# A change to a kernel

A Trainium2 kernel in raw Bass. Each change is traced through the code before it is run; then its result is given, and at the end why.

## The inputs

From the reference program:

~~~python
D_MODEL = 1024
BATCH = 1
SEQ = 2048
DEPTH = 1
DEC_BATCH = 1
DEC_SEQ = 64
PAST_LEN = 128
CHUNK = 64
EPS = 1e-6
NEG_INF = -1e30
MLA_HEADS = 8
MLA_NOPE = 64
MLA_ROPE = 32
MLA_V = 64
Q_LORA = 256
KV_LORA = 128
ROPE_BASE = 10000.0
MLA_SCALE = 1.0 / math.sqrt(MLA_NOPE + MLA_ROPE)
Q_BLOCK = 128
SWA_HEADS = 8
SWA_KV_HEADS = 2
SWA_GROUP = SWA_HEADS // SWA_KV_HEADS
SWA_HEAD_DIM = 64
WINDOW = 128
WIN_CHUNKS = WINDOW // CHUNK
SWA_SCALE = 1.0 / math.sqrt(SWA_HEAD_DIM)
N_BUCKETS = 32
MAX_DISTANCE = 128
D_FF = 2816
CONV_W = 3
MLA_WIDTH = MLA_HEADS * MLA_V
SWA_WIDTH = SWA_HEADS * SWA_HEAD_DIM
SWA_KV_WIDTH = SWA_KV_HEADS * SWA_HEAD_DIM
D_MIX = MLA_WIDTH + SWA_WIDTH
D_IN = Q_LORA + KV_LORA + MLA_ROPE + SWA_WIDTH + 2 * SWA_KV_WIDTH
IN_SPLIT_POINTS = (Q_LORA, Q_LORA + KV_LORA, Q_LORA + KV_LORA + MLA_ROPE,
                   Q_LORA + KV_LORA + MLA_ROPE + SWA_WIDTH,
                   Q_LORA + KV_LORA + MLA_ROPE + SWA_WIDTH + SWA_KV_WIDTH)
def setup_inputs(seed: int = 0) -> dict:
    key = jax.random.key(seed)
    ks = jax.random.split(key, 32)
    f32 = jnp.float32
    def nrm(k, shape, scale):
        return jax.random.normal(k, shape, f32) * scale
    def gain(k, n):
        return 1.0 + 0.05 * jax.random.normal(k, (DEPTH, n), f32)
    return {
        "x_prompt": nrm(ks[0], (BATCH, SEQ, D_MODEL), 1.0),
        "x_sample": nrm(ks[1], (DEC_BATCH, DEC_SEQ, D_MODEL), 1.0),
        "cache_mla_ckv": nrm(ks[2], (DEPTH, DEC_BATCH, PAST_LEN, KV_LORA), 1.0),
        "cache_mla_kpe": nrm(ks[3], (DEPTH, DEC_BATCH, PAST_LEN, MLA_ROPE), 1.0),
        "cache_swa_k": nrm(ks[4], (DEPTH, DEC_BATCH, WINDOW, SWA_KV_HEADS, SWA_HEAD_DIM), 1.0),
        "cache_swa_v": nrm(ks[5], (DEPTH, DEC_BATCH, WINDOW, SWA_KV_HEADS, SWA_HEAD_DIM), 1.0),
        "state_ffn_conv": nrm(ks[6], (DEPTH, DEC_BATCH, CONV_W - 1, 2 * D_FF), 1.0),
        "rel_bias": nrm(ks[7], (N_BUCKETS, SWA_HEADS), 0.2),
        "g_attn_pre": gain(ks[8], D_MODEL),
        "g_attn_post": gain(ks[9], D_MODEL),
        "g_ffn_pre": gain(ks[10], D_MODEL),
        "g_ffn_post": gain(ks[11], D_MODEL),
        "w_in": nrm(ks[12], (DEPTH, D_MODEL, D_IN), D_MODEL ** -0.5),
        "g_q": gain(ks[13], Q_LORA),
        "w_uq": nrm(ks[14], (DEPTH, Q_LORA, MLA_HEADS * (MLA_NOPE + MLA_ROPE)), Q_LORA ** -0.5),
        "g_kv": gain(ks[15], KV_LORA),
        "w_ukv": nrm(ks[16], (DEPTH, KV_LORA, MLA_HEADS * (MLA_NOPE + MLA_V)), KV_LORA ** -0.5),
        "swa_sinks": nrm(ks[17], (DEPTH, SWA_HEADS), 0.5),
        "w_out": nrm(ks[18], (DEPTH, D_MIX, D_MODEL), D_MIX ** -0.5),
        "w_up": nrm(ks[19], (DEPTH, D_MODEL, 2 * D_FF), D_MODEL ** -0.5),
        "conv_w": nrm(ks[20], (DEPTH, CONV_W, 2 * D_FF), CONV_W ** -0.5),
        "conv_b": nrm(ks[21], (DEPTH, 2 * D_FF), 0.01),
        "w_down": nrm(ks[22], (DEPTH, D_FF, D_MODEL), D_FF ** -0.5),
    }
def setup_inputs(seed=0):
    import zlib
    import numpy as np
    out = dict(_drawn_inputs(seed))
    spreads = {}
    factors = {'swa_sinks': 8.0, 'conv_b': 6.622}
    for name, (base, spread) in spreads.items():
        noise = np.random.default_rng([zlib.crc32(name.encode()), seed]).standard_normal(out[name].shape)
        drawn = base * np.exp(spread * noise) if base else spread * noise
        out[name] = __import__('jax').numpy.asarray(drawn.astype(out[name].dtype))
    for name, factor in factors.items():
        out[name] = (out[name] * factor).astype(out[name].dtype)
    return out
~~~

## The kernel

This version passes the check below. Parts that the changes do not touch are left out, as marked.

~~~python
from contextlib import ExitStack
import concourse.bass as bass
from concourse import mybir
ALU = mybir.AluOpType
ACT = mybir.ActivationFunctionType
F32 = mybir.dt.float32
F32R = mybir.dt.float32r
AX_X = mybir.AxisListType.X
P = 128
D_MODEL = 1024
SEQ = 2048
DEC = 64
# ... lines 13 to 33 left out
TOK = SEQ + DEC
KEYS = TOK + PAST
KD = D_MODEL // P
KF = D_FF // P
BLOCKS = 5
TB = 424
TL = TOK - (BLOCKS - 1) * TB
# ... lines 41 to 48 left out
        def sb(name, shape, dt=F32):
# ... lines 50 to 67 left out
        ones = sb("pi_ones", [P, P])
        ss = sb("pi_ss", [P, TB])
        rms = sb("pi_rms", [P, 2, TB])
        rstd = sb("pi_rstd", [P, 2, TB])
# ... lines 72 to 78 left out
        eps_col = sb("pi_eps", [P, 1])
# ... lines 80 to 123 left out
        sq_made = sem("pi_sq_made")
        sq_added = sem("pi_sq_added")
        summed = [sem("pi_summed0"), sem("pi_summed1"), sem("pi_summed2")]
        rms_made = [sem("pi_rms0"), sem("pi_rms1"), sem("pi_rms2")]
        rstd_made = [sem("pi_rstd0"), sem("pi_rstd1"), sem("pi_rstd2")]
# ... lines 129 to 153 left out
        def cols(b):
            return TB * b, TB if b < BLOCKS - 1 else TL
# ... lines 156 to 159 left out
        after = [[0, 1], [2, 3], [4], [5, 6], [7], [8, 9], [10, 11], [12, 13], [], []]
# ... lines 161 to 195 left out
            def load_x(b):
                sp.wait_ge(x_split, 8 * b)
                if b > 1:
                    sp.wait_ge(sq_made, 8 * (b - 1))
                else:
                    sp.wait_ge(first_sq, KD)
                sp.dma_start(x_raw[:, :, 0:TB], d["x"][:, :, TB * b:TB * (b + 1)]).then_inc(x_in, 16)
# ... lines 203 to 478 left out
            def invert(kind, b, n):
                dve.wait_ge(rms_made[kind], b + 1)
                dve.reciprocal(rstd[:, min(kind, 1), 0:n], rms[:, min(kind, 1), 0:n]).then_inc(rstd_made[kind], 1)
                dve.wait_ge(rstd_made[kind], b + 1)
# ... lines 483 to 711 left out
    def sb(name, shape, dt=F32):
# ... lines 713 to 719 left out
    bias = sb("wa_bias", [P, HEADS, W2])
# ... lines 721 to 750 left out
    normed = sem("wa_normed")
# ... lines 752 to 798 left out
        cols = bass.ds(t * P, P) if n == P else slice(SEQ, TOK)
# ... lines 800 to 909 left out
        walk(pool, nothing, scale, nothing, between=between)
# ... lines 911 to 1045 left out
    def sb(name, shape, dt=F32):
# ... lines 1047 to 1053 left out
    def sb(name, shape, dt=F32):
# ... lines 1055 to 1066 left out
    part, top, turned_top, sums, rec = own
# ... lines 1068 to 1085 left out
    normed = sem("la_normed")
    v_hi_made = sem("la_v_hi_made")
    v_split = sem("la_v_split")
    def cols(u):
        return (u * UQ, UQ) if u < 4 else (SEQ, DEC)
# ... lines 1091 to 1168 left out
    LAST = HEADS // 2 - 1
# ... lines 1170 to 1483 left out
        def invert(i, p, pos):
            n, a = cols(ORDER[pos])[1], place(p, pos)
            dve.wait_ge(moved[a], 80 * earlier_there(i, p, pos) + 32)
            dve.reciprocal(rec[0:n // CE, a], sums[0:n // CE, a]).then_inc(rec_done, 1)
# ... lines 1488 to 1523 left out
    ps = rooms.enter_context(nc.psum_tensor("at_ps", [P, 8, 512], F32))
# ... lines 1525 to 1547 left out
def mix_and_ffn(nc, d, mix, attend, old_sems):
    with ExitStack() as ctx:
        def sb(name, shape, dt=F32):
            return ctx.enter_context(nc.sbuf_tensor(name, shape, dt))
        def sem(name):
            return ctx.enter_context(nc.semaphore(name))
# ... lines 1554 to 1557 left out
        ones = sb("mf_ones", [P, P])
        conv_w = sb("mf_conv_w", [P, 3, 2 * KF])
        conv_b = sb("mf_conv_b", [P, 2 * KF])
        gains = sb("mf_gains", [P, 3, KD])
        eps_col = sb("mf_eps", [P, 1])
        ps = ctx.enter_context(nc.psum_tensor("mf_ps", [P, 8, 512], F32))
        KH = KD // 2
        SW = TOK // 4
        HB = SW // 2
        PRODUCTS = 7
        B11, T2, T3, T4, T1, B22, B21 = range(PRODUCTS)
        X_AT = {B11: ("area", 12288), T2: ("room", 0), T3: ("area", 14400), T4: ("area", 0), T1: ("area", 28824),
# ... lines 1570 to 1585 left out
        def rounded_part(at, n):
            with ExitStack() as below:
                if at:
                    below.enter_context(nc.sbuf_tensor(f"mf_below_{at}_{n}", [P, at], F32))
                return below.enter_context(nc.sbuf_tensor(f"mf_rounded_{at}_{n}", [P, n], F32R))
# ... lines 1591 to 1593 left out
        area = sb("mf_area", [P, AREA])
        def tiles_of(at, count, n, of=area):
# ... lines 1596 to 1600 left out
        def rounded_tiles(at, count, n, of=area):
# ... lines 1602 to 1607 left out
        yo = [tiles_of(19072, KD, TB), tiles_of(22464, KD, TB)]
        sq = tiles_of(25856, 2, TB)
        ss = [area[:, 27552:27552 + TB], area[:, 26704:26704 + TB]]
        rstd = [area[:, 28400:28400 + TB], area[:, 27128:27128 + TB]]
        rms = area[:, 27976:27976 + TB]
# ... lines 1613 to 1617 left out
        for i in range(PRODUCTS):
            of, at = homes[X_AT[i][0]], X_AT[i][1]
# ... lines 1620 to 1639 left out
        cv = [area[:, 19072:19072 + UW], area[:, 20132:20132 + UW]]
# ... lines 1641 to 1647 stand in the diff
        h_raw = [tiles_of(at, z - a, TB) for a, z, at in H_GROUPS]
# ... lines 1649 to 1667 left out
        xn_out = [sem("mf_xn_out0"), sem("mf_xn_out1")]
        yo_out = sem("mf_yo_out")
        late_in = [sem("mf_late_in0"), sem("mf_late_in1")]
        late_out = [sem("mf_late_out0"), sem("mf_late_out1")]
        chunk_done = sem("mf_chunk_done")
        evacuated = sem("mf_evacuated")
        sq_made = sem("mf_sq_made")
        sq_added = sem("mf_sq_added")
        summed = sem("mf_summed")
        rms_made = sem("mf_rms_made")
        rstd_made = sem("mf_rstd_made")
        x1_part = sem("mf_x1_part")
        x1_made = sem("mf_x1_made")
        xn_made = sem("mf_xn_made")
# ... lines 1682 to 1688 left out
        corner_kept = sem("mf_corner_kept")
        mixed = sem("mf_mixed")
# ... lines 1691 to 1707 left out
        LAST = BLOCKS - 1
        OC = KD * BLOCKS
        QUADS = 2 * KF
        DC = OC + PRODUCTS * QUADS
        UW_C = KD + 2 * QUADS
        def cols(b):
            return TB * b, TB if b < LAST else TL
        def product(q, i):
            return OC + PRODUCTS * q + i + 1
# ... lines 1717 to 1730 stand in the diff
        def square_place(what):
            return (sq_down[min(what[1], 1)] if what[0] == "down" else sq)[:, squares[what] % 2]
# ... lines 1733 to 1739 left out
        def corner(s):
            return (((slice(0, 2), slice(0, HB), slice(2, 2 + SW)),) if s == 0 else
# ... lines 1742 to 1751 stand in the diff
        def _(sp):
            sp.sem_clear(old_sems)
            attend["sync"](sp)
            sp.dma_start(eps_col[:], d["eps"]).then_inc(const_in, 16)
            sp.dma_start(gains[:], d["gains"]).then_inc(const_in, 16)
            def load_a(b):
                col, n = cols(b)
# ... lines 1759 to 1761 left out
            def load_x(b):
                col, n = cols(b)
                if b >= 2:
                    sp.wait_ge(xn_out[b % 2], 32 * (b // 2))
                sp.dma_start(xo[b % 2][:, :, 0:n], d["x"][:, :, col:col + n]).then_inc(x_in[b % 2], 16)
# ... lines 1767 to 1769 left out
            def keep_x1(c, part):
                col, n = cols(c)
                sp.wait_ge(x1_made, KD * c + KH * (part + 1))
                of = slice(KH * part, KH * (part + 1))
                sp.dma_start(d["x1_scr"][:, of, col:col + n], xo[c % 2][:, of, 0:n]).then_inc(x1_out[c % 2], 16)
            def keep_xn(c, part):
                col, n = cols(c)
                sp.wait_ge(xn_made, KD * c + KH * (part + 1))
                of = slice(KH * part, KH * (part + 1))
                sp.dma_start(d["xn_scr"][:, of, col:col + n], xo[c % 2][:, of, 0:n]).then_inc(xn_out[c % 2], 16)
            def load_left(s, i, x, part):
                of = slice(KH * part, KH * (part + 1))
                if s == 0:
                    sp.dma_start(x_raw[i], d["xn_scr"][:, of, 0:SW]).then_inc(xr_in[x], 16)
                else:
                    sp.dma_start(x_raw[i][:, :, 0:DEC], d["xn_scr"][:, of, SEQ:TOK]).then_inc(xr_in[x], 16)
                    sp.dma_start(x_raw[i][:, :, DEC:SW], d["xn_scr"][:, of, 2 * SW:3 * SW - DEC]).then_inc(xr_in[x], 16)
            def load_right(s, i, x, part):
                of = slice(KH * part, KH * (part + 1))
                at = SW if s == 0 else 3 * SW - DEC
                sp.dma_start(x_raw[i], d["xn_scr"][:, of, at:at + SW]).then_inc(xr_in[x], 16)
            def load_weights(q, x):
                tile = 2 * (q % KF) + (1 if x in (A21, A22) else 0)
                of = slice(0, KH) if x in (A11, A21) else slice(KH, KD)
# ... lines 1794 to 1799 left out
            def load_h(b, g):
                a, z, _ = H_GROUPS[g]
                col, n = cols(b)
                sp.dma_start(h_raw[g][:, :, 0:n], d["h_rows"][:, a:z, col:col + n]).then_inc(h_in[g], 16)
            load_x(0)
# ... lines 1805 to 1810 left out
            for b in range(1, LAST):
# ... lines 1812 to 1867 stand in the diff
                if s == 0:
                    sp.dma_start(d["h_scr"][f][:, 0:2 * SW], cv[1][:, 0:2 * SW]).then_inc(h_out, 16)
                else:
                    sp.dma_start(d["h_scr"][f][:, SEQ:TOK], cv[1][:, 0:DEC]).then_inc(h_out, 16)
                    sp.dma_start(d["h_scr"][f][:, 2 * SW:SEQ], cv[1][:, DEC + 2:2 * SW + 2]).then_inc(h_out, 16)
            for q in range(QUADS):
                nxt, turn, last = q + 2 < QUADS, q == KF - 1, q == QUADS - 1
# ... lines 1875 to 1890 stand in the diff
                if turn or last:
                    sp.wait_ge(chunk_done, product(q, 1))
                if turn:
                    load_right(1, T2, 2, 1)
# ... lines 1895 to 1910 left out
                if turn:
                    load_left(1, T4, 3, 1)
# ... lines 1913 to 1922 stand in the diff
                sp.wait_ge(chunk_done, product(q, 6))
                if nxt:
                    load_weights(q + 2, A12)
                if turn:
                    load_left(1, B21, 5, 1)
            def load_x1(b):
                col, n = cols(b)
                sp.wait_ge(y_made, KD * b) if b else sp.wait_ge(chunk_done, down_chunk(0, KD - 1, 0) + 1)
                sp.dma_start(x1d[:, :, 0:n], d["x1_scr"][:, :, col:col + n]).then_inc(x1_in, 16)
            def keep_y(b, part):
                col, n = cols(b)
                of = slice(KH * part, KH * (part + 1))
# ... lines 1935 to 1960 left out
            for j in range(0, KD, 2):
                col, n = cols(LAST)
# ... lines 1963 to 1968 left out
        def _(pool):
# ... lines 1970 to 1974 left out
            def add_square(what, kind, tile, n, first):
                i = squares[what]
                pool.wait_ge(sq_made, i + 1)
                if first:
                    pool.tensor_copy(ss[kind][:, 0:n], tile[:, 0:n]).then_inc(sq_added, 1)
                else:
                    pool.wait_ge(sq_added, i)
                    pool.tensor_tensor(ss[kind][:, 0:n], tile[:, 0:n], ss[kind][:, 0:n], ALU.add).then_inc(sq_added, 1)
            for b in range(BLOCKS):
                for j in range(KD):
# ... lines 1985 to 1998 stand in the diff
                        pool.wait_ge(summed, NORMS + b)
                    if b == LAST and j == KD - 1:
                        break
                    add_square(("down", b, j), 0, square_place(("down", b, j)), cols(b)[1], j == 0)
        @block.tensor
        def _(pe):
            attend["tensor"](pe)
            def out_chunk(b, j):
# ... lines 2007 to 2012 left out
                for k in range(KD):
                    if j == 0:
                        pe.wait_ge(att_split, KD * b + k + 1)
                    for m, (w, x) in enumerate(((hi, a_hi), (hi, a_lo), (lo, a_hi))):
                        mm = pe.matmul(acc[:, t % 2, 0:n], w[:, k], x[b % 2][:, k, 0:n],
                                       start=(k == 0 and m == 0), stop=(k == KD - 1 and m == 2))
                mm.then_inc(chunk_done, 1)
            def norm(idx, what, kind, n):
                pe.wait_ge(sq_added, squares[what] + 1)
                if idx:
                    pe.wait_ge(rms_made, idx)
# ... lines 2024 to 2036 stand in the diff
                for j in range(KD):
# ... lines 2038 to 2044 stand in the diff
                first, spare = (3, 0) if p else (0, 3)
                slots = (first, 1, 2, spare, 1, 2, first)
                for i in range(PRODUCTS):
                    if i in (0, 3):
                        pe.wait_ge(w_split, KD + 2 * q + (1 if i == 0 else 2))
# ... lines 2050 to 2062 stand in the diff
                        pe.wait_ge(mixed, 6 * q + 2)
# ... lines 2064 to 2066 left out
                    for k in range(KH):
                        if q % KF == 0:
                            pe.wait_ge(x_split, PRODUCTS * KH * s + KH * i + k + 1)
                        for m, (w, x) in enumerate(((hi, x_hi[i][k]), (hi, x_lo[i][:, k]), (lo, x_hi[i][k]))):
                            for e in range(2):
                                mm = pe.matmul(pair[slots[i]][:, e], w[:, k], x[:, e * HB:(e + 1) * HB],
# ... lines 2073 to 2082 stand in the diff
                n, t = cols(b)[1], KD * b + m
                c = 2 * KD * b + 2 * m + half
                pe.wait_ge(w_split, UW_C + c + 1)
                if half == 0:
                    pe.wait_ge(evacuated, OC + t - 1) if t >= 2 else pe.wait_ge(mixed, 6 * QUADS - 3)
                for k in range(HALF):
# ... lines 2089 to 2091 left out
                    for e, (w, x) in enumerate(((w_hi, h_hi), (w_hi, h_lo), (w_lo, h_hi))):
                        mm = pe.matmul(acc[:, t % 2, 0:n], w[:, half, k], x(b, kk)[:, 0:n],
# ... lines 2094 to 2111 left out
        def _(act):
# ... lines 2113 to 2123 left out
            def out_tile(b, j):
                n, t = cols(b)[1], KD * b + j
                act.wait_ge(chunk_done, t + 1)
                square(("out", b, j), acc[:, t % 2, 0:n]).then_inc(sq_made, 1)
                if b >= 2:
                    act.wait_ge(x1_made, KD * (b - 2) + j + 1)
                act.activation(yo[b % 2][:, j, 0:n], acc[:, t % 2, 0:n], ACT.Copy).then_inc(evacuated, 1)
            def invert(idx, n):
                act.wait_ge(summed, idx + 1)
                if idx:
                    act.wait_ge(rstd_made, idx)
                else:
# ... lines 2136 to 2146 stand in the diff
                square(("res", c, t), xo[c % 2][:, t, 0:n]).then_inc(sq_made, 1)
# ... lines 2148 to 2152 left out
            def up_weights(q, part):
# ... lines 2154 to 2157 left out
                elif q == 0:
# ... lines 2159 to 2165 stand in the diff
                else:
                    act.activation(a_hi_b[p], a_raw_b[p], ACT.Copy).then_inc(w_hi_made, 1)
            def x_round(s, i):
                left, right = 16 + 32 * s, 16 + 16 * s
                if i == B11:
                    act.wait_ge(xr_in[0], left)
                elif i == B22:
                    act.wait_ge(xr_in[4], right)
                elif i == B21:
                    act.wait_ge(xr_in[5], left)
                else:
                    act.wait_ge(t_made, 4 * s + {T2: 2, T3: 4, T4: 3, T1: 1}[i])
                if s:
                    act.wait_ge(chunk_done, product(KF - 1, i))
# ... lines 2180 to 2188 stand in the diff
                    act.activation(x_hi[i][k], x_raw[i][:, k], ACT.Copy).then_inc(x_hi_made, 1)
            for b in range(BLOCKS):
                for j in range(KD):
# ... lines 2192 to 2194 left out
                        out_weights(j + 2)
# ... lines 2196 to 2212 stand in the diff
                if q:
                    act.wait_ge(conv_part, 4 * q)
                for bank, of, to in corner(s):
# ... lines 2216 to 2218 left out
                    else:
                        op = act.activation(dst, pair[first][:, bank, of], ACT.Copy)
                op.then_inc(corner_kept, 1)
            def tap(q, g):
# ... lines 2223 to 2226 left out
                if g:
                    act.wait_ge(mixed, 6 * q + 5)
                    act.wait_ge(h_out, stores_of_h(q))
                else:
                    act.wait_ge(mixed, 6 * q + 6)
                    act.wait_ge(corner_kept, q + 1)
                    if q:
# ... lines 2234 to 2240 stand in the diff
                    act.activation(halo[:, tile], u[g][:, 2 * SW:2 * SW + 2], ACT.Copy)
# ... lines 2242 to 2247 left out
                act.activation(cv[g][:, 0:n], u[g][:, 2:2 + n], ACT.Identity, bias=conv_b[:, tile:tile + 1],
                               scale=conv_w[:, 2, tile:tile + 1]).then_inc(tap_made, 1)
# ... lines 2250 to 2253 left out
            def first_out(q):
                act.wait_ge(chunk_done, product(q, 0))
                if q:
# ... lines 2257 to 2272 stand in the diff
                if q:
                    gelu(q - 1)
# ... lines 2275 to 2281 stand in the diff
                if q + 1 < QUADS:
                    up_weights(q + 1, 0)
# ... lines 2284 to 2291 stand in the diff
                if q + 1 < QUADS:
# ... lines 2293 to 2351 left out
        def _(dve):
# ... lines 2353 to 2362 left out
            def invert(idx, kind, n):
                dve.wait_ge(rms_made, idx + 1)
                dve.reciprocal(rstd[kind][:, 0:n], rms[:, 0:n]).then_inc(rstd_made, 1)
                dve.wait_ge(rstd_made, idx + 1)
            def residual(c, j, yt, xt):
                n = cols(c)[1]
                dve.scalar_tensor_tensor(out=yt[:, 0:n], in0=yt[:, 0:n], scalar=gains[:, 0, j:j + 1], in1=rstd[0][:, 0:n],
                                         op0=ALU.mult, op1=ALU.mult).then_inc(x1_part, 1)
                dve.wait_ge(x1_part, KD * c + j + 1)
                dve.tensor_tensor(xt[:, 0:n], yt[:, 0:n], xt[:, 0:n], ALU.add).then_inc(x1_made, 1)
# ... lines 2373 to 2378 left out
            def normed(c, j):
                n = cols(c)[1]
                if j == 0:
                    dve.wait_ge(x1_out[c % 2], 32 * (c // 2 + 1))
                    dve.wait_ge(sq_made, squares["res", c, KD - 1] + 1)
                tile = xo[c % 2][:, j, 0:n]
                dve.scalar_tensor_tensor(out=tile, in0=tile, scalar=gains[:, 1, j:j + 1], in1=rstd[1][:, 0:n],
                                         op0=ALU.mult, op1=ALU.mult).then_inc(xn_made, 1)
# ... lines 2387 to 2413 left out
            def x_sums(s, i):
                left, right = 16 + 32 * s, 16 + 16 * s
                if i == T1:
                    dve.wait_ge(xr_in[0], left)
                    dve.wait_ge(xr_in[1], right)
                    if s:
                        dve.wait_ge(chunk_done, product(KF - 1, 4))
                    else:
                        dve.wait_ge(xn_out[0], 64)
                    dve.tensor_tensor(x_raw[T1], x_raw[T3], x_raw[B11], ALU.subtract).then_inc(t_made, 1)
                elif i == T3:
                    dve.wait_ge(xr_in[4], right)
                    dve.tensor_tensor(x_raw[T3], x_raw[B22], x_raw[T3], ALU.subtract).then_inc(t_made, 1)
                elif i == T2:
                    dve.wait_ge(xr_in[2], right)
                    dve.wait_ge(t_made, 4 * s + 1)
                    dve.tensor_tensor(x_raw[T2], x_raw[T2], x_raw[T1], ALU.subtract).then_inc(t_made, 1)
                else:
                    dve.wait_ge(xr_in[3], left)
                    dve.wait_ge(t_made, 4 * s + 2)
                    dve.tensor_tensor(x_raw[T4], x_raw[T2], x_raw[T4], ALU.subtract).then_inc(t_made, 1)
            def x_low(s, i):
                if i in (B11, T1):
                    dve.wait_ge(t_made, 4 * s + (1 if i == B11 else 2))
                if i == T2:
                    dve.wait_ge(t_made, 4 * s + 3)
                if i == B22:
                    dve.wait_ge(t_made, 4 * s + 4)
                for k in range(KH):
                    dve.wait_ge(x_hi_made, PRODUCTS * KH * s + KH * i + k + 1)
                    dve.tensor_tensor(x_lo[i][:, k], x_raw[i][:, k], x_hi[i][k].bitcast(F32),
                                      ALU.subtract).then_inc(x_split, 1)
            for b in range(BLOCKS):
                for j in range(KD):
                    if b == 0 and j < KD - 2:
                        out_weights(j + 2)
                    if b and j == 0:
                        invert(2 * b - 2, 0, cols(b - 1)[1])
# ... lines 2452 to 2479 stand in the diff
            def halves(tile):
# ... lines 2481 to 2484 left out
            def mix_first(q):
# ... lines 2486 to 2488 left out
                dve.tensor_tensor(right(0, s), pair[1], halves(u[0][:, 2:2 + SW]), ALU.add).then_inc(mixed, 1)
            def mix_second(q):
                s = q // KF
# ... lines 2492 to 2498 stand in the diff
                dve.wait_ge(chunk_done, product(q, 3))
                dve.wait_ge(mixed, 6 * q + 2)
                for bank, of, to in corner(s):
                    if s == 0:
                        op = dve.tensor_tensor(halves(u[1][:, to]), right(1, s), pair[spare], ALU.subtract)
                    else:
                        op = dve.tensor_tensor(u[1][:, to], right(1, s)[:, bank, of], pair[spare][:, bank, of], ALU.subtract)
                op.then_inc(mixed, 1)
# ... lines 2507 to 2517 left out
            def conv(q, g):
# ... lines 2519 to 2522 left out
                dve.scalar_tensor_tensor(out=cv[g][:, 0:n], in0=u[g][:, 1:1 + n], scalar=conv_w[:, 1, tile:tile + 1],
                                         in1=cv[g][:, 0:n], op0=ALU.mult, op1=ALU.add).then_inc(conv_part, 1)
                dve.wait_ge(conv_part, x + 1)
                dve.scalar_tensor_tensor(out=cv[g][:, 0:n], in0=u[g][:, 0:n], scalar=conv_w[:, 0, tile:tile + 1],
                                         in1=cv[g][:, 0:n], op0=ALU.mult, op1=ALU.add).then_inc(conv_part, 1)
            def glu(q):
# ... lines 2529 to 2545 stand in the diff
                dve.tensor_tensor(w_lo[:, half], wd_raw[half], w_hi[:, half].bitcast(F32), ALU.subtract).then_inc(w_split, 1)
# ... lines 2547 to 2551 left out
            for q in range(QUADS):
# ... lines 2553 to 2567 left out
                if first:
                    x_low(s, T1)
                    x_low(s, B22)
# ... lines 2571 to 2576 left out
                    down_weights(0)
# ... lines 2578 to 2589 stand in the diff
                    x_sums(1, T2)
                    x_sums(1, T4)
                    x_low(1, T2)
# ... lines 2593 to 2634 left out
            def scale(j):
# ... lines 2636 to 2639 left out
            for j in range(KD):
                if j < KD - 1:
                    scale(j + 1)
# ... lines 2643 to 2646 left out
def encoder_layer(nc, d):
# ... lines 2648 to 2654 stand in the diff
    d["inv_scr"] = nc.dram_tensor("inv_scr", (4, 512), F32, kind="Internal").ap()
# ... lines 2656 to 2658 left out
    with ExitStack() as ctx:
# ... lines 2660 to 2668 left out
        early = {"room": room,
                 "qkv_in": [ctx.enter_context(nc.semaphore(f"early_qkv_in{p}")) for p in range(2)]}
# ... lines 2671 to 2689 left out
        with ExitStack() as inner:
            ahead = {"ident": early["ident"], "in": ctx.enter_context(nc.semaphore("ahead_in")),
                     "v_in": ctx.enter_context(nc.semaphore("ahead_v_in")),
                     "head_in": [ctx.enter_context(nc.semaphore(f"ahead_head_in{g}")) for g in range(2)]}
# ... lines 2694 to 2787 left out
    for name, shape in outs.items():
        d[name] = nc.dram_tensor(f"out_{name}", shape, mybir.dt.float32, kind="ExternalOutput").ap()
    for name, shape in scratch.items():
# ... lines 2791 to 2810 left out
~~~

## The check

Each version is built for the chip and then run in the instruction-level simulator with its race detector on. The run must end, and the outputs must be finite and agree with the reference within bounds. A version can fail by a data race, a semaphore race, a deadlock, NaN or inf, wrong values, a read of memory that it has not written, or a refusal by the build. The simulator fills memory that was never written with NaN and refuses most reads of bytes that still belong to an earlier tile.

## Change 1, to the kernel above

~~~diff
--- before.py
+++ after.py
@@ -1641,7 +1641,6 @@
         late_y = [area[:, 18576:18576 + TB], area[:, 32640:32640 + TB]]
         late_x = [area[:, 32216:32216 + TB], area[:, 33064:33064 + TB]]
         pair = [ps[:, 2 * g:2 * g + 2, 0:HB] for g in range(4)]
-        late_st = ps[:, 6:8, HB:HB + TL // 2]
         def operands_of(at):
             return area[:, at:at + HALF * P].rearrange("p (k m) -> p k m", k=HALF)
         H_GROUPS = ((0, 5, 12272), (5, 10, 22456), (10, 12, 24576), (12, 13, 14392), (13, 15, 18048), (15, 22, 28824))
@@ -1717,14 +1716,15 @@
         def down_chunk(b, m, half):
             return DC + 2 * KD * b + 2 * m + half
         sq_down = [tiles_of(2 * TB, 2, TB, room), tiles_of(19072, 2, TB)]
+        LATE = [(c, j) for c in (LAST - 1, LAST) for j in range(KD)]
         squares = {}
         for b in range(BLOCKS):
             for j in range(KD):
                 squares["out", b, j] = len(squares)
-                for t in (2 * j - 2, 2 * j - 1) if b and 1 <= j <= 4 else ():
+                for t in (2 * j - 2, 2 * j - 1) if 0 < b < LAST and 1 <= j <= 4 else ():
                     squares["res", b - 1, t] = len(squares)
-        for j in range(KD):
-            squares["res", LAST, j] = len(squares)
+        for c, j in LATE:
+            squares["res", c, j] = len(squares)
         for b in range(BLOCKS):
             for j in range(KD):
                 squares["down", b, j] = len(squares)
@@ -1742,10 +1742,13 @@
                     ((0, slice(0, DEC), slice(2, 2 + DEC)), (0, slice(DEC, HB), slice(4 + DEC, 4 + HB)),
                      (1, slice(0, HB), slice(4 + HB, 4 + SW))))
         def late_x1(q):
-            return q - 1 if 1 <= q <= KD else None
+            return [t for t in range(len(LATE)) if q == (1 if t < KD else 2) + t // 2]
         def late_xn(q):
-            return q - KD - 3 if KD + 3 <= q < 2 * KD + 3 else None
-        LATE_NORM = (0, KD + 2)
+            return [t for t in range(len(LATE)) if q == KD + 2 + t // 2]
+        LATE_NORM = (0, 6, 12)
+        LATE_ROOT = (4, 9, 13)
+        LATE_NO = 2 * LAST - 1
+        LATE_OF = (("out", LAST), ("res", LAST - 1), ("res", LAST))
         def splits_at(j):
             return {3: (0, 1), 4: (2, 3), 5: (4, 5, 6, 7)}.get(j, ())
         @block.sync
@@ -1812,56 +1815,65 @@
                 load_a(b + 1)
                 if b >= 2:
                     keep_xn(b - 2, 1)
-                load_x(b)
+                if b < LAST - 1:
+                    load_x(b)
                 keep_x1(b - 1, 0)
                 keep_x1(b - 1, 1)
                 keep_xn(b - 1, 0)
+            def keep_yo(b):
+                n = cols(b)[1]
+                sp.wait_ge(evacuated, KD * (b + 1))
+                for part in range(2):
+                    of = slice(KH * part, KH * (part + 1))
+                    sp.dma_start(d["yo_scr"][b - LAST + 1][:, of, 0:n], yo[b % 2][:, of, 0:n]).then_inc(yo_out, 16)
             sp.wait_ge(chunk_done, KD * LAST)
+            load_left(0, B11, 0, 0)
+            keep_yo(LAST - 1)
             keep_xn(LAST - 2, 1)
-            load_left(0, B11, 0, 0)
             sp.wait_ge(chunk_done, KD * LAST + 2)
             for x in (A21, A22, A11, A12):
                 load_weights(0, x)
-            keep_x1(LAST - 1, 0)
             sp.wait_ge(xn_out[0], 64)
             load_right(0, T3, 1, 0)
             load_right(0, T2, 2, 1)
-            keep_x1(LAST - 1, 1)
             sp.wait_ge(chunk_done, KD * LAST + 5)
             load_left(0, T4, 3, 1)
             sp.wait_ge(chunk_done, KD * LAST + 7)
             load_right(0, B22, 4, 1)
-            keep_xn(LAST - 1, 0)
             sp.wait_ge(chunk_done, OC)
             load_left(0, B21, 5, 1)
             for x in (A21, A22, A11, A12):
                 load_weights(1, x)
-            keep_xn(LAST - 1, 1)
-            sp.wait_ge(evacuated, OC)
-            for part in range(2):
-                of = slice(KH * part, KH * (part + 1))
-                sp.dma_start(d["yo_scr"][:, of], yo[LAST % 2][:, of, 0:TL]).then_inc(yo_out, 16)
-            last_col = cols(LAST)[0]
-            def late_first(j):
+            keep_yo(LAST)
+            def late_first(t):
+                c, j = LATE[t]
+                col, n = cols(c)
+                if t == 0:
+                    sp.wait_ge(xn_out[1], 32)
                 if j == 0:
-                    sp.wait_ge(yo_out, 32)
-                    sp.wait_ge(xn_out[1], 64)
-                if j >= 2:
-                    sp.wait_ge(late_out[j % 2], 16 * (j // 2))
-                    sp.wait_ge(sq_added, squares["res", LAST, j - 2] + 1)
-                sp.dma_start(late_y[j % 2][:, 0:TL], d["yo_scr"][:, j]).then_inc(late_in[j % 2], 16)
-                sp.dma_start(late_x[j % 2][:, 0:TL], d["x"][:, j, last_col:TOK]).then_inc(late_in[j % 2], 16)
-            def late_first_out(j):
-                sp.wait_ge(x1_made, KD * LAST + j + 1)
-                sp.dma_start(d["x1_scr"][:, j, last_col:TOK], late_x[j % 2][:, 0:TL]).then_inc(late_out[j % 2], 16)
-            def late_second(j):
-                sp.wait_ge(late_out[j % 2], 16 * (KH + j // 2))
-                if j < 2:
+                    sp.wait_ge(yo_out, 32 * (c - LAST + 2))
+                if t >= 2:
+                    sp.wait_ge(late_out[t % 2], 16 * (t // 2))
+                    sp.wait_ge(sq_added, squares["res", *LATE[t - 2]] + 1)
+                sp.dma_start(late_y[t % 2][:, 0:n], d["yo_scr"][c - LAST + 1][:, j, 0:n]).then_inc(late_in[t % 2], 16)
+                sp.dma_start(late_x[t % 2][:, 0:n], d["x"][:, j, col:col + n]).then_inc(late_in[t % 2], 16)
+            def late_first_out(t):
+                c, j = LATE[t]
+                col, n = cols(c)
+                sp.wait_ge(x1_made, KD * c + j + 1)
+                sp.dma_start(d["x1_scr"][:, j, col:col + n], late_x[t % 2][:, 0:n]).then_inc(late_out[t % 2], 16)
+            def late_second(t):
+                c, j = LATE[t]
+                col, n = cols(c)
+                sp.wait_ge(late_out[t % 2], 16 * (KD + t // 2))
+                if t < 2:
                     sp.wait_ge(sq_added, squares["res", LAST, KD - 1] + 1)
-                sp.dma_start(late_x[j % 2][:, 0:TL], d["x1_scr"][:, j, last_col:TOK]).then_inc(late_in[j % 2], 16)
-            def late_second_out(j):
-                sp.wait_ge(xn_made, KD * LAST + j + 1)
-                sp.dma_start(d["xn_scr"][:, j, last_col:TOK], late_y[j % 2][:, 0:TL]).then_inc(late_out[j % 2], 16)
+                sp.dma_start(late_x[t % 2][:, 0:n], d["x1_scr"][:, j, col:col + n]).then_inc(late_in[t % 2], 16)
+            def late_second_out(t):
+                c, j = LATE[t]
+                col, n = cols(c)
+                sp.wait_ge(xn_made, KD * c + j + 1)
+                sp.dma_start(d["xn_scr"][:, j, col:col + n], late_y[t % 2][:, 0:n]).then_inc(late_out[t % 2], 16)
             def keep_h(q):
                 sp.wait_ge(h_made, q + 1)
                 s, f = divmod(q, KF)
@@ -1875,16 +1887,16 @@
                 if last:
                     sp.wait_ge(h_out, stores_of_h(KF))
                     load_down(0)
-                if late_x1(q) is not None:
-                    late_first(late_x1(q))
-                if late_xn(q) is not None:
-                    late_second(late_xn(q))
+                for t in late_x1(q):
+                    late_first(t)
+                for t in late_xn(q):
+                    late_second(t)
                 sp.wait_ge(chunk_done, product(q, 0))
                 if nxt:
                     load_weights(q + 2, A11)
                 if turn:
                     for p in range(2):
-                        sp.wait_ge(late_out[p], 16 * KD)
+                        sp.wait_ge(late_out[p], 16 * 2 * KD)
                     load_left(1, B11, 0, 0)
                 if last:
                     load_h(0, 0)
@@ -1913,10 +1925,10 @@
                 if last:
                     sp.wait_ge(chunk_done, product(q, 4))
                     load_h(0, 5)
-                if late_x1(q) is not None:
-                    late_first_out(late_x1(q))
-                if late_xn(q) is not None:
-                    late_second_out(late_xn(q))
+                for t in late_x1(q):
+                    late_first_out(t)
+                for t in late_xn(q):
+                    late_second_out(t)
                 if turn:
                     sp.wait_ge(chunk_done, product(q, 5))
                     load_right(1, B22, 4, 1)
@@ -1985,14 +1997,14 @@
                     if b and j == 0:
                         pool.wait_ge(summed, 2 * b - 1)
                     add_square(("out", b, j), 0, sq[:, squares["out", b, j] % 2], cols(b)[1], j == 0)
-                    for t in (2 * j - 2, 2 * j - 1) if b and 1 <= j <= 4 else ():
+                    for t in (2 * j - 2, 2 * j - 1) if 0 < b < LAST and 1 <= j <= 4 else ():
                         if t == 0 and b >= 2:
                             pool.wait_ge(summed, 2 * b - 2)
                         add_square(("res", b - 1, t), 1, sq[:, squares["res", b - 1, t] % 2], cols(b - 1)[1], t == 0)
-            for j in range(KD):
+            for t, (c, j) in enumerate(LATE):
                 if j == 0:
-                    pool.wait_ge(summed, 2 * LAST + 1)
-                add_square(("res", LAST, j), 0, late_y[j % 2], TL, j == 0)
+                    pool.wait_ge(summed, LATE_NO + 1 + t // KD)
+                add_square(("res", c, j), 0, late_y[t % 2], cols(c)[1], j == 0)
             for b in range(BLOCKS):
                 for j in range(KD):
                     if j == 0:
@@ -2024,13 +2036,15 @@
                 else:
                     pe.wait_ge(prep, 1)
                 pe.matmul(st[:, 0:n], ones[:], ss[kind][:, 0:n], start=True, stop=True).then_inc(summed, 1)
-            def late_norm(idx, what):
-                pe.wait_ge(sq_added, squares[what] + 1)
-                pe.wait_ge(rms_made, idx)
-                if idx > 2 * LAST:
-                    pe.wait_ge(corner_kept, LATE_NORM[1])
+            def late_norm(x, q):
+                kind, c = LATE_OF[x]
+                h = cols(c)[1] // 2
+                pe.wait_ge(sq_added, squares[kind, c, KD - 1] + 1)
+                pe.wait_ge(rms_made, LATE_NO + x)
+                if q:
+                    pe.wait_ge(corner_kept, q)
                 for e in range(2):
-                    mm = pe.matmul(late_st[:, e], ones[:], ss[0][:, e * TL // 2:(e + 1) * TL // 2], start=True, stop=True,
+                    mm = pe.matmul(ps[:, 6 + e, HB:HB + h], ones[:], ss[0][:, e * h:(e + 1) * h], start=True, stop=True,
                                    skip_group_check=True)
                 mm.then_inc(summed, 1)
             for b in range(BLOCKS):
@@ -2038,7 +2052,7 @@
                     out_chunk(b, j)
                     if b and j == 0:
                         norm(2 * b - 2, ("out", b - 1, KD - 1), 0, cols(b - 1)[1])
-                    if b and j == 6:
+                    if 0 < b < LAST and j == 6:
                         norm(2 * b - 1, ("res", b - 1, KD - 1), 1, cols(b - 1)[1])
             def quad(q):
                 s, p = divmod(q, KF)[0], q % 2
@@ -2050,13 +2064,13 @@
                     if i == 0:
                         pe.wait_ge(evacuated, OC) if q == 0 else pe.wait_ge(mixed, 6 * q - 3)
                     if i == 1:
-                        pe.wait_ge(rms_made, 2 * LAST) if q == 0 else pe.wait_ge(mixed, 6 * q - 1)
+                        pe.wait_ge(rms_made, LATE_NO) if q == 0 else pe.wait_ge(mixed, 6 * q - 1)
                     if i == 2 and q:
                         pe.wait_ge(mixed, 6 * q)
                     if i == 3 and q:
                         pe.wait_ge(corner_kept, q)
                     if i == 3 and q in LATE_NORM:
-                        pe.wait_ge(rms_made, 2 * LAST + LATE_NORM.index(q) + 1)
+                        pe.wait_ge(rms_made, LATE_NO + LATE_NORM.index(q) + 1)
                     if i == 4:
                         pe.wait_ge(mixed, 6 * q + 1)
                     if i == 5:
@@ -2073,10 +2087,8 @@
                                                start=(k == 0 and m == 0 and i < 6), stop=(k == KH - 1 and m == 2),
                                                skip_group_check=True)
                     mm.then_inc(chunk_done, 1)
-                    if i == 1 and q == LATE_NORM[0]:
-                        late_norm(2 * LAST, ("out", LAST, KD - 1))
-                    if i == 1 and q == LATE_NORM[1]:
-                        late_norm(2 * LAST + 1, ("res", LAST, KD - 1))
+                    if i == 1 and q in LATE_NORM:
+                        late_norm(LATE_NORM.index(q), q)
             for q in range(QUADS):
                 quad(q)
             def down(b, m, half):
@@ -2136,11 +2148,12 @@
                     act.wait_ge(const_in, 80)
                 act.activation(rms[:, 0:n], st[:, 0:n], ACT.Sqrt, bias=eps_col[:, 0:1],
                                scale=1.0 / D_MODEL).then_inc(rms_made, 1)
-            def late_invert(idx):
-                act.wait_ge(summed, idx + 1)
-                act.wait_ge(rstd_made, idx)
-                act.activation(rms[:, 0:TL].rearrange("p (a c) -> p a c", a=2), late_st, ACT.Sqrt, bias=eps_col[:, 0:1],
-                               scale=1.0 / D_MODEL).then_inc(rms_made, 1)
+            def late_invert(x):
+                h = cols(LATE_OF[x][1])[1] // 2
+                act.wait_ge(summed, LATE_NO + x + 1)
+                act.wait_ge(rstd_made, LATE_NO + x)
+                act.activation(rms[:, 0:2 * h].rearrange("p (a c) -> p a c", a=2), ps[:, 6:8, HB:HB + h], ACT.Sqrt,
+                               bias=eps_col[:, 0:1], scale=1.0 / D_MODEL).then_inc(rms_made, 1)
             def res_square(c, t):
                 n = cols(c)[1]
                 act.wait_ge(x1_made, KD * c + t + 1)
@@ -2159,7 +2172,7 @@
                     act.wait_ge(chunk_done, KD * LAST + 2)
                 else:
                     act.wait_ge(chunk_done, OC)
-                    act.wait_ge(xn_made, KD * LAST)
+                    act.wait_ge(xn_made, KD * (LAST - 1))
                     act.wait_ge(sq_added, squares["out", LAST, KD - 1] + 1)
                 if part == 0:
                     act.activation(a_hi_a[p], a_raw_a[p], ACT.Copy).then_inc(w_hi_made, 1)
@@ -2180,9 +2193,9 @@
                 elif i == B11:
                     act.wait_ge(xn_out[0], 64)
                 elif i == T2:
-                    act.wait_ge(x1_made, KD * LAST)
+                    act.wait_ge(yo_out, 32)
                 elif i == B21:
-                    act.wait_ge(xn_out[1], 64)
+                    act.wait_ge(xn_out[1], 32)
                 else:
                     act.wait_ge(chunk_done, OC)
                 for k in range(KH):
@@ -2196,17 +2209,19 @@
                     out_tile(b, j)
                     if b and j == 0:
                         invert(2 * b - 2, cols(b - 1)[1])
-                    if b and j == 6:
+                    if 0 < b < LAST and j == 6:
                         invert(2 * b - 1, cols(b - 1)[1])
-                    for t in (2 * j - 2, 2 * j - 1) if b and 1 <= j <= 4 else ():
+                    for t in (2 * j - 2, 2 * j - 1) if 0 < b < LAST and 1 <= j <= 4 else ():
                         res_square(b - 1, t)
                     for k in splits_at(j) if b < LAST else ():
                         att(b + 1, k)
                     if b == LAST and j == 5:
                         up_weights(0, 0)
                         up_weights(0, 1)
+                    if b == LAST and j == 3:
+                        x_round(0, B11)
                     if b == LAST and j == 6:
-                        x_round(0, B11)
+                        x_round(0, T2)
             def corner_out(q):
                 s, first = divmod(q, KF)[0], 3 if q % 2 else 0
                 act.wait_ge(chunk_done, product(q, 6))
@@ -2234,7 +2249,7 @@
                         act.wait_ge(h_made, q)
                 if q == 0:
                     act.wait_ge(prep, 2)
-                    act.wait_ge(yo_out, 32)
+                    act.wait_ge(yo_out, 64)
                 if s == 0:
                     act.activation(u[g][:, 0:2], halo[:, tile], ACT.Copy).then_inc(halo_used, 1)
                     act.wait_ge(halo_used, x + 1)
@@ -2257,16 +2272,16 @@
                     act.wait_ge(conv_part, 4 * q)
                 act.activation(u[0][:, 2:2 + SW].rearrange("p (a c) -> p a c", a=2), pair[3 if q % 2 else 0],
                                ACT.Copy).then_inc(first_kept, 1)
-            def late_square(j):
-                act.wait_ge(x1_made, KD * LAST + j + 1)
-                act.activation(late_y[j % 2][:, 0:TL], late_x[j % 2][:, 0:TL], ACT.Square).then_inc(sq_made, 1)
+            def late_square(t):
+                c, j = LATE[t]
+                n = cols(c)[1]
+                act.wait_ge(x1_made, KD * c + j + 1)
+                act.activation(late_y[t % 2][:, 0:n], late_x[t % 2][:, 0:n], ACT.Square).then_inc(sq_made, 1)
             for q in range(QUADS):
                 s = q // KF
                 if q:
                     corner_out(q - 1)
                     tap(q - 1, 0)
-                if q == 0:
-                    x_round(0, T2)
                 if q % KF == 0 and s:
                     x_round(s, T3)
                 first_out(q)
@@ -2275,7 +2290,7 @@
                 if q == 0:
                     x_round(0, T3)
                 if q in LATE_NORM:
-                    late_invert(2 * LAST + LATE_NORM.index(q))
+                    late_invert(LATE_NORM.index(q))
                 if q % KF == 0:
                     for i in (T4, T1, B22):
                         x_round(s, i)
@@ -2284,8 +2299,8 @@
                     up_weights(q + 1, 1)
                 if q % KF == 0:
                     x_round(s, B21)
-                if late_x1(q) is not None:
-                    late_square(late_x1(q))
+                for t in late_x1(q):
+                    late_square(t)
                 if q == KF - 1:
                     x_round(1, B11)
                     x_round(1, T2)
@@ -2452,28 +2467,26 @@
                     if b >= 2 and j == 0:
                         normed(b - 2, 6)
                         normed(b - 2, 7)
-                    for t in (2 * j - 2, 2 * j - 1) if b and 1 <= j <= 4 else ():
+                    for t in (2 * j - 2, 2 * j - 1) if 0 < b < LAST and 1 <= j <= 4 else ():
                         out_residual(b - 1, t)
                     for k in splits_at(j) if b < LAST else ():
                         att(b + 1, k)
                     if b == LAST and j == 4:
+                        x_sums(0, T1)
+                        x_low(0, B11)
                         sums(0, 0)
                         sums(0, 1)
                     if b == LAST and j == 5:
                         up_weights(0, 0)
                         up_weights(0, 1)
-                    if b and j == 6:
+                        x_sums(0, T2)
+                    if 0 < b < LAST and j == 6:
                         invert(2 * b - 1, 1, cols(b - 1)[1])
                         normed(b - 1, 0)
                         normed(b - 1, 1)
-                    if b and j == 7:
+                    if 0 < b < LAST and j == 7:
                         for t in range(2, 6):
                             normed(b - 1, t)
-            normed(LAST - 1, 6)
-            normed(LAST - 1, 7)
-            x_sums(0, T1)
-            x_low(0, B11)
-            x_sums(0, T2)
             x_sums(0, T4)
             x_low(0, T2)
             x_sums(0, T3)
@@ -2492,7 +2505,7 @@
                 dve.wait_ge(chunk_done, product(q, 2))
                 dve.wait_ge(mixed, 6 * q + 1)
                 if q == 0:
-                    dve.wait_ge(yo_out, 32)
+                    dve.wait_ge(yo_out, 64)
                 dve.tensor_tensor(right(1, s), pair[2], right(0, s), ALU.add).then_inc(mixed, 1)
             def mix_lower_left(q):
                 s, spare = q // KF, 0 if q % 2 else 3
@@ -2529,17 +2542,19 @@
                 n = place_of(q // KF)[2]
                 dve.wait_ge(gelu_done, q + 1)
                 dve.tensor_tensor(cv[1][:, 0:n], cv[0][:, 0:n], cv[1][:, 0:n], ALU.mult).then_inc(h_made, 1)
-            def late_residual(j):
-                dve.wait_ge(late_in[j % 2], 32 * (j // 2 + 1))
-                residual(LAST, j, late_y[j % 2], late_x[j % 2])
-            def late_normed(j):
-                dve.wait_ge(late_in[j % 2], 32 * KH + 16 * (j // 2 + 1))
-                if j >= 2:
-                    dve.wait_ge(late_out[j % 2], 16 * (KH + j // 2))
+            def late_residual(t):
+                dve.wait_ge(late_in[t % 2], 32 * (t // 2 + 1))
+                residual(*LATE[t], late_y[t % 2], late_x[t % 2])
+            def late_normed(t):
+                c, j = LATE[t]
+                n = cols(c)[1]
+                dve.wait_ge(late_in[t % 2], 32 * KD + 16 * (t // 2 + 1))
+                if t >= 2:
+                    dve.wait_ge(late_out[t % 2], 16 * (KD + t // 2))
                 else:
                     dve.wait_ge(sq_added, squares["res", LAST, KD - 1] + 1)
-                dve.scalar_tensor_tensor(out=late_y[j % 2][:, 0:TL], in0=late_x[j % 2][:, 0:TL], scalar=gains[:, 1, j:j + 1],
-                                         in1=rstd[0][:, 0:TL], op0=ALU.mult, op1=ALU.mult).then_inc(xn_made, 1)
+                dve.scalar_tensor_tensor(out=late_y[t % 2][:, 0:n], in0=late_x[t % 2][:, 0:n], scalar=gains[:, 1, j:j + 1],
+                                         in1=rstd[0][:, 0:n], op0=ALU.mult, op1=ALU.mult).then_inc(xn_made, 1)
             def down_weights(c):
                 half = c % 2
                 dve.wait_ge(w_hi_made, UW_C + c + 1)
@@ -2578,12 +2593,15 @@
                 if first:
                     x_low(s, B21)
                 mix_right(q)
-                if q in LATE_NORM:
-                    invert(2 * LAST + LATE_NORM.index(q), 0, TL)
-                if late_x1(q) is not None:
-                    late_residual(late_x1(q))
-                if late_xn(q) is not None:
-                    late_normed(late_xn(q))
+                for t in late_x1(q):
+                    late_residual(t)
+                for t in late_xn(q):
+                    late_normed(t)
+                if q in LATE_ROOT:
+                    x = LATE_ROOT.index(q)
+                    if x == 2:
+                        dve.wait_ge(xn_made, KD * LAST)
+                    invert(LATE_NO + x, 0, cols(LATE_OF[x][1])[1])
                 if turn:
                     x_sums(1, T1)
                     x_low(1, B11)
@@ -2648,7 +2666,7 @@
     for name, shape in (("bias_far", (P, HEADS, 2 * P)), ("qn_scr", (HEADS * NOPE, 2, TOK)), ("qr_scr", (HEADS * ROPE, 2, TOK)),
                         ("kn_scr", (HEADS * NOPE, 2, KEYS)), ("kpe_scr", (ROPE, 2, KEYS)), ("vt_scr", (KEYS, HEADS * V_DIM))):
         d[name] = nc.dram_tensor(name, shape, F32, kind="Internal").ap()
-    for name, shape in (("x1_scr", (P, KD, TOK)), ("xn_scr", (P, KD, TOK)), ("yo_scr", (P, KD, TL)), ("h_scr", (KF, P, TOK))):
+    for name, shape in (("x1_scr", (P, KD, TOK)), ("xn_scr", (P, KD, TOK)), ("yo_scr", (2, P, KD, TB)), ("h_scr", (KF, P, TOK)), ("up_keep", (2, P, 7 * D_MODEL))):
         d[name] = nc.dram_tensor(name, shape, F32, kind="Internal").ap()
     d["h_rows"] = d["h_scr"].rearrange("k p t -> p k t")
     d["sum_scr"] = nc.dram_tensor("sum_scr", (4, 512), F32, kind="Internal").ap()
~~~

### Trace

1. The hunks in order.
- 1641: `late_st` removed.
- 1717: `LATE` has 16 entries, blocks 3 and 4. Residual squares of block 3 move after `("out", 4, *)`.
- 1742: `late_x1`, `late_xn` become lists; new `LATE_NORM`, `LATE_ROOT`, `LATE_NO` = 7, `LATE_OF`.
- 1812 (SP): no `load_x(3)`, no `keep_x1(3)`/`keep_xn(3)`; `keep_yo(3)` and `keep_yo(4)` added; `load_left(0, B11, 0, 0)` moves earlier; late loads and stores go by `t`.
- 1875, 1913: late lists; the turn waits for `late_out` 256.
- 1985 (Pool): late adds over 16 tiles into `ss[0]`.
- 2024 to 2073 (PE): `late_norm` at q = 0, 6, 12 in banks 6 and 7.
- 2136 to 2284 (ACT): `late_invert`, `x_round` placed earlier, waits `xn_out[1]` 32 and `yo_out` 32/64, `late_square(t)`.
- 2452 to 2578 (DVE): earlier sums, late work by `t`, inversions at q = 4, 9, 13.
- 2648: `yo_scr` becomes (2, P, 8, 424); `up_keep` is added and no printed line uses it.

2. Norm numbering. Outs of blocks 0..3 take idx 0, 2, 4, 6 and residuals of 0..2 take 1, 3, 5, so seven norms precede the late ones and `LATE_NO` = 7 agrees. Late ones are 7, 8, 9, total ten as before, so Pool's `NORMS + b` needs no new total. Squares still total 80 before "down" (40 out, 24 + 16 res). ACT and Pool both finish the out tiles of block 4 before `LATE`, matching the dictionary order.

3. Is `rstd[0]` overwritten too early? It holds out 3 (idx 6) for residuals t = 0..7 at q = 1..4. `invert(7)` follows the residuals of q = 4 on DVE, and each residual waits `x1_part`, which covers its read of `rstd[0]`. Out 4 then serves t = 8..15 at q = 6..9; idx 8 is inverted after q = 9; t = 0..7 are normalised at q = 10..13; `dve.wait_ge(xn_made, KD * LAST)` (32 = 24 + 8) precedes idx 9; t = 8..15 follow at q = 14..17. `rms` is safe: `late_invert(x)` waits `rstd_made` 7 + x. This closes.

4. `ss[0]` and PSUM. Pool at t = 0 waits `summed` 8 and at t = 8 waits 9, so the earlier sums have been read. `late_norm(1)` at q = 6 needs squares made by ACT at q = 4. Widths are h = 208 or 212, ending at column 476 of 512. At even q, `spare` = 3 and the odd quad before used `first` = 3; `corner_kept` ≥ q covers ACT's last read of it. At i = 3 PE waits `rms_made` 7 + index + 1 before writing banks 6 and 7 again. The Trainium skill says a first matmul clears bits over the whole bank, and no open group lies there at i = 1. No collision and no lost partial sum.

5. Late buffers. Middle trip t = 8 (q = 6): `late_first` waits `late_out[0]` 64 and the add of t = 6; `late_in[0]` must reach 160 = 32 · 5. Last trip t = 15: `late_in[1]` 256. `late_second(0)` waits `late_out[0]` 128, all eight first stores of that parity, and the last res add. `late_normed(2)` waits `late_in[0]` 256 + 32 and `late_out[0]` 144. Final counts are 16 · 16 = 256, as the turn asks. These counts agree.

6. Can `yo_out` ≥ 32 be met by a mixture of both `keep_yo` calls? ACT runs `x_round(0, T2)`, with its `act.wait_ge(yo_out, 32)`, after `out_tile(4, 6)` and before `out_tile(4, 7)`. `keep_yo(4)` waits `evacuated` 40, which only the latter completes. The second pair is therefore issued after the first has landed, and no semaphore race arises here.

7. Could the earlier x work deadlock? SP issues B11 after `chunk_done` 32, then stores the rest of block 2 when DVE has done `normed(2, 7)` at b = 4, j = 0. ACT's `x_round(0, B11)` after j = 3 needs `xr_in[0]` and `xn_out[0]` 64. DVE's `x_sums(0, T1)` at j = 4 needs T3, loaded after `chunk_done` 34. ACT's T2 at j = 6 needs `t_made` 2 from DVE at j = 5, which follows weights rounded by ACT at j = 5. PE needs no later item for chunks of block 4. No printed wait closes a cycle.

8. Waits lost with removed blocks. `load_x(b)` contains `sp.wait_ge(xn_out[b % 2], 32 * (b // 2))`. For b = 3 that was `xn_out[1]` ≥ 32: both stores of block 1 into `xn_scr` had landed. The new `if b < LAST - 1: load_x(b)` runs it for b = 1 and 2 only; b = 1 waits nothing and b = 2 waits `xn_out[0]`.

9. Who needs block 1? `load_left(0, B11, 0, 0)` reads `d["xn_scr"][:, of, 0:SW]`, columns 0..527. Block 1 occupies columns 424..847, written by `keep_xn(1, 0)` (at b = 2) and `keep_xn(1, 1)` (at b = 3), which increment `xn_out[1]`. Columns 424..527 of rows 0..3 thus come from `keep_xn(1, 0)`. The load follows only `sp.wait_ge(chunk_done, KD * LAST)`.

10. Does another path order it? Completion of that store shows only through `xn_out[1]`. The printed waits on it are `late_first(0)` at q = 1 (`xn_out[1]`, 32) and ACT's B21 rounding in quad 0, both later. DVE's `normed` waits `x1_out`, a different store. PE's `chunk_done` 32 rests on `att_split`, `evacuated` and norms, none of which waits on `xn_out[1]`. `keep_xn` waits `xn_made`, which precedes the store. Same-queue issue does not serve: the Trainium skill states that a DMA reading what an earlier DMA wrote may see stale data even on one queue, and that the completion semaphore is the ordering. Parts of `load_a` and the lines before the SP loop are left out; nothing printed puts such a wait there.

11. The same gap recurs: `load_right(0, T3, 1, 0)` and `load_right(0, T2, 2, 1)` read columns 528..1055, block 1 up to 847, after `xn_out[0]` 64 only, which covers blocks 0 and 2. `load_left(0, T4, 3, 1)` reads block 1's second part likewise. Block 0 is covered by `load_x(2)`'s wait on `xn_out[0]` 32.

12. The destination of B11 also lost the preceding `xn_made` 24 wait from `keep_xn(2, 1)`. The overlap of `x_raw[B11]` with other tiles is in left-out lines, so nothing is concluded from it.

13. Weighing: late counts, PSUM and `rstd` reuse hold. The remaining fault is an unordered DRAM read after write on `xn_scr`, met first at `load_left(0, B11, 0, 0)`. The store is issued about a block earlier, so values would probably be right in simulated time, but no wait orders the pair. The forecast is a data race on `xn_scr`, with a left-out wait as the main way to a pass.

Verdict before the run: it fails with a data race (chance of passing: 29 in 100).

### Result

The version passed the check. It also gave the right result on a Trainium2 chip.

## Why change 1 passed

A near version failed with a data race:

~~~text
RaceCondition: Single-core race (core 0)
WRITE(mf_area) without proper synchronization with prior op READ(mf_area) which is DVE instruction #1727, but this WRITE is only synchronized with DVE instructions through #1722.
[cut]
~~~

From that version to this one:

~~~diff
--- before.py
+++ after.py
@@ -2600,4 +2600,6 @@
                 if q in LATE_ROOT:
                     x = LATE_ROOT.index(q)
+                    if x == 2:
+                        dve.wait_ge(xn_made, KD * LAST)
                     invert(LATE_NO + x, 0, cols(LATE_OF[x][1])[1])
                 if turn:
~~~

The riskiest reuse is `rstd[0]`, which now serves three late norms in turn. `late_normed(0)` to `late_normed(7)` read it at q = 10 to 13. At q = 13 the reciprocal of `invert(LATE_NO + 2, ...)` overwrites it directly after `late_normed(7)` on the same engine. `dve.wait_ge(xn_made, KD * LAST)` holds it: 24 from blocks 0 to 2 plus 8 makes 32, so the eighth reader has finished. The near version lacks only that wait. Its message reports a `mf_area` write against a DVE read at #1727, synchronised only through #1722. The pair is likely that reciprocal and one of the last normalisations. The earlier inversions need no such line, since `residual` waits on `x1_part`.

The `xn_scr` loads hold although `load_x(3)` and its wait are gone. SP issues `keep_xn(1, 1)`, then both `keep_x1(2, ...)`. `normed(2, 0)` waits `x1_out[0]` at 64. `keep_xn(2, 0)` needs `xn_made` 20, and the load follows. The Trainium skill's DMA page says a semaphore increment lands only after every earlier write of that SDMA engine, across queues. These 128-partition stores use all 16 engines, so block 1 has landed. Whether the checker reasons this way is not run.

The trace in hindsight. Step 10 went wrong. It dismissed "DVE's `normed` waits `x1_out`, a different store", assuming that only `xn_out[1]` could show block 1's stores as landed. The printed order answers this: `keep_x1(b - 1, 0)` and `keep_x1(b - 1, 1)` at b = 3 are issued after `keep_xn(b - 2, 1)`. `dve.wait_ge(x1_out[c % 2], 32 * (c // 2 + 1))` then needs their full counts, and SP's `keep_xn(2, 0)` waits on the result. The skill's warning about two DMAs on one queue concerns a pair with no completion wait; here there is one, on a later store that uses all 16 engines. The last sentence of step 9 ("follows only") and the gap claimed in step 11 fall with it, though their columns and counts stand: the same chain also precedes the T3, T2 and T4 loads. In step 13 the claim that no wait orders the pair, and the forecast built on it, were wrong. Step 3 was right and closed the near version's race at its exact line. The counts in steps 2, 4 and 5 stand on recount.

To carry over. When a removed block takes a DMA wait with it, check whether a later all-16-engine DMA from the same issuing queue is waited on in full before the read. When one buffer serves several norms in turn, check that each overwrite waits for its last reader.
